# A change to a kernel

A Trainium2 kernel in Tile. Each change is traced through the code before it is run; then its result is given, and at the end why.

## The inputs

From the reference program:

~~~python
D_MODEL = 1024
BATCH = 1
SEQ = 1024
DEPTH = 1
PLE_DIM = 256
N_HEADS = 8
N_KV = 2
HPG = N_HEADS // N_KV
HEAD_DIM = 64
ROT_DIM = HEAD_DIM // 4
ROPE_THETA = 500000.0
CMP_BLOCK = 32
CMP_STRIDE = 16
CMP_HIDDEN = 128
SEL_BLOCK = 64
SEL_TOPK = 16
WINDOW = 512
Q_BLOCK = 128
CONV_CH = 512
CONV_WIDTH = 31
FFN_DIM = 2816
FFN_CONV_WIDTH = 3
EPS = 1e-6
NEG = -1e30
FORCED_SCORE = 1e6
ATT_W = N_HEADS * HEAD_DIM
KV_W = N_KV * HEAD_DIM
IN_COLS = ATT_W + 6 * KV_W + 3 * N_HEADS + 2 * CONV_CH + 2 * D_MODEL
kernel_name = "hybrid_nsa_conformer_convffn_block"
_first_inputs = setup_inputs
_narrow_inputs = setup_inputs
~~~

The reference program's inputs, by name, type and shape:

~~~text
x: float32 [1, 1024, 1024]
p: float32 [1, 1, 1024, 256]
positions: int32 [1, 1024]
norm_mix_g: float32 [1, 1024]
w_in: float32 [1, 1024, 4376]
pe_k: float32 [1, 32, 64]
pe_v: float32 [1, 32, 64]
cmp_k_w1: float32 [1, 2048, 128]
cmp_k_w2: float32 [1, 128, 64]
cmp_v_w1: float32 [1, 2048, 128]
cmp_v_w2: float32 [1, 128, 64]
conv_dw_w: float32 [1, 31, 1, 512]
conv_dw_b: float32 [1, 512]
conv_ln_g: float32 [1, 512]
conv_ln_b: float32 [1, 512]
w_a: float32 [1, 512, 1024]
w_b: float32 [1, 512, 1024]
w_o: float32 [1, 1024, 1024]
norm_ffn_g: float32 [1, 1024]
w_up: float32 [1, 1024, 5632]
ffn_dw_w: float32 [1, 3, 1, 5632]
ffn_dw_b: float32 [1, 5632]
w_down: float32 [1, 2816, 1024]
norm_ple_g: float32 [1, 1024]
w_ple_gate: float32 [1, 1024, 1024]
w_ple_proj: float32 [1, 256, 1024]
norm_final_g: float32 [1024]
~~~

## The kernel

This version passes the check below. Parts that the changes do not touch are left out, as marked.

~~~python
from contextlib import ExitStack
import numpy as np
import concourse.bass as bass
import concourse.tile as tile
from concourse import mybir
from concourse._compat import with_exitstack
F32 = mybir.dt.float32
F32R = mybir.dt.float32r
BF16 = mybir.dt.bfloat16
I32 = mybir.dt.int32
AF = mybir.ActivationFunctionType
OP = mybir.AluOpType
AX = mybir.AxisListType
P = 128
T = 1024
D = 1024
KD = D // P
NCH = T // P
FFN = 2816
# ... lines 20 to 45 left out
def block_kernel(ctx, tc, xT, pT, pos, par_d, w_in, ck1, ck2, cv1, cv2, w_a, w_b, w_o, w_up, w_down,
                 w_pg, w_pp, outT):
    nc = tc.nc
    sb = ctx.enter_context(tc.tile_pool(name="sb", bufs=1))
    dr = ctx.enter_context(tc.tile_pool(name="dr", bufs=1, space=bass.MemoryType.DRAM))
    BUFS = {"sums": 3, "nm": 4, "rr": 3, "H": 4, "M": 4}
    count = [0]
    pools, where = {}, {}
    def open_pool(name, side=None, **bufs):
        pool = tc.tile_pool(name=name, bufs=1, side=side, reuse_waits="tile")
        pools[name] = pool, pool.__enter__(), bufs
        where.update({tag: pools[name][1] for tag in bufs})
        BUFS.update(bufs)
    def close_pool(*names):
        for name in names:
            pool, tiles, bufs = pools.pop(name)
            pool.__exit__(None, None, None)
            for tag in [tag for tag in bufs if where[tag] is tiles]:
                del where[tag]
# ... lines 65 to 74 stand in the diff
        if psum[0] is not None:
            psum[0].__exit__(None, None, None)
        psum[0] = tc.tile_pool(name="ps", bufs=1, space=bass.MemoryType.PSUM, reuse_waits="tile")
        psum[1] = psum[0].__enter__()
        PB.clear()
        PB.update(banks)
    def ps(tag, shape):
        count[0] += 1
        return psum[1].tile(shape, F32, name=f"ps{tag}_{count[0]}", tag="ps" + tag, bufs=PB[tag])
    conv_ps = tc.tile_pool(name="conv_ps", bufs=1, space=bass.MemoryType.PSUM, reuse_waits="tile")
    conv_banks = conv_ps.__enter__()
    psum_banks(A=2, PT=1, F=1)
    def f(ap):
        return ap.bitcast(F32)
    HALF = [slice(0, 512), slice(512, 1024)]
    def split_w(raw, shape, hi_tag="wh", lo_tag="wl", eng=nc.gpsimd):
        hi = t(hi_tag, shape, F32R)
        lo = t(lo_tag, shape, F32R)
        nc.scalar.activation(hi, raw, AF.Copy)
        eng.tensor_tensor(lo, raw, f(hi), op=OP.subtract)
        return hi, lo
    def load_w(src, shape, hi_tag="wh", lo_tag="wl", raw_tag="raw", eng=nc.gpsimd):
        raw = t(raw_tag, shape)
        nc.sync.dma_start(raw, src)
        return split_w(raw, shape, hi_tag, lo_tag, eng)
# ... lines 100 to 103 left out
    def product(pz, w, xh, xl, o=0):
        n = len(xh)
        for k in range(n):
            hi, lo = w[0][:, k, o:o + P], w[1][:, k, o:o + P]
            for s in HALF:
                nc.tensor.matmul(pz[:, s], hi, xh[k][:, s], start=k == 0, stop=False)
                nc.tensor.matmul(pz[:, s], hi, xl[k][:, s], start=False, stop=False)
            for s in HALF:
                nc.tensor.matmul(pz[:, s], lo, xh[k][:, s], start=False, stop=k == n - 1)
    def wcols(w, c0, n, k0=0, k1=KD):
        return w[k0 * P:k1 * P, c0:c0 + n].rearrange("(k p) c -> p k c", p=P)
    par = sb.tile([P, N_PAR], F32, name="par")
    nc.sync.dma_start(par, par_d)
    ident = sb.tile([P, P], F32, name="ident")
    nc.gpsimd.memset(ident, 0.0)
    nc.gpsimd.affine_select(out=ident, in_=ident, pattern=[[-1, P]], compare_op=OP.not_equal, fill=1.0,
# ... lines 120 to 126 stand in the diff
    nc.vector.memset(mhalf, -0.5)
    def rstd_part(sqs, c0, n, tag0="F", tag="PT"):
        cs, s = slice(c0, c0 + n), slice(c0 * P, (c0 + n) * P)
        pt = ps(tag0, [P, n])
        for c in range(n):
            for i, sq in enumerate(sqs):
                nc.tensor.matmul(pt[:, c:c + 1], sq[:, c * P:(c + 1) * P], ones, start=i == 0,
                                 stop=i + 1 == len(sqs))
        first = nc.vector.tensor_scalar(rT[:, cs], pt, 1.0 / D, EPS, op0=OP.mult, op1=OP.add)
        mark = nc.gpsimd.tensor_tensor(rT[:, cs], rT[:, cs], mhalf[:, cs], op=OP.pow)
        pr = ps(tag, [P, n * P])
        for c in range(n):
            nc.tensor.matmul(pr[:, c * P:(c + 1) * P], rT[:, c0 + c:c0 + c + 1].to_broadcast([P, P]), ident,
                             start=True, stop=True)
        return [first, mark, nc.scalar.activation(Rs[:, s], pr, AF.Copy)]
    def rstd(sq, *tags):
        return rstd_part([sq[0]], 0, 4, *tags) + rstd_part([sq[1]], 4, 4, *tags)
    def queued_after(*marks):
        st = ExitStack()
        for m in marks:
            st.enter_context(tc.issue_after(m.ins))
        return st
    def split_gain(j, src, goff, uh, ul):
        g = par[:, goff + j:goff + j + 1]
        hi = nc.scalar.activation(uh, src, AF.Copy, scale=g)
        return hi, nc.vector.scalar_tensor_tensor(ul, src, g, f(uh), op0=OP.mult, op1=OP.subtract)
    def add_sq_half(j, src, sq, hf, eng):
        if j == 0:
            nc.scalar.activation(sq[hf], src[:, HALF[hf]], AF.Square)
        else:
            s = t("PW", [P, 512])
            nc.scalar.activation(s, src[:, HALF[hf]], AF.Square)
            eng.tensor_tensor(sq[hf], sq[hf], s, op=OP.add)
    def new_sq():
        return [t("PW", [P, 512]) for _ in range(2)]
    def add_sq(j, src, sq, *engs):
        for hf in range(2):
            add_sq_half(j, src, sq, hf, engs[hf % len(engs)])
    uh, ul = [], []
    for k in range(KD):
        uh.append(t("U1" if k < 4 else "U2", [P, T], F32R))
        ul.append(t("U1" if k < 4 else "U2", [P, T], F32R))
    sq = new_sq()
    xts, split_marks = [], []
    w_first = load_w(wcols(w_in, C_GLU, P), [P, KD, P])
    for k in range(KD):
        xt = t("H" if k < 4 else "M", [P, T])
        for s in HALF if k < 2 else [slice(0, T)]:
            nc.sync.dma_start(xt[:, s], xT[k * P:(k + 1) * P, s])
            marks = split_gain(k, xt[:, s], O_GMIX, uh[k][:, s], ul[k][:, s])
        xts.append(xt)
        split_marks.append(marks)
        if k == 5:
            w_second = load_w(wcols(w_in, C_GLU + 512, P), [P, KD, P])
# ... lines 181 to 185 left out
    rTh = sb.tile([P, NCH], F32, name="rTh")
    nc.vector.tensor_scalar(rTh, rT, 0.5, None, op0=OP.mult)
    scr = t("Q", [P, T])
    msk = sb.tile([P, 6, P], BF16, name="msk")
# ... lines 190 to 200 left out
    cmask = sb.tile([P, 120], BF16, name="cmask")
    nc.vector.tensor_copy(cmask, cms)
    valid = sb.tile([P, 1], F32, name="valid")
# ... lines 204 to 207 left out
    posi = sb.tile([P, NP], I32, name="posi")
# ... lines 209 to 212 left out
    posf = sb.tile([P, NP], F32, name="posf")
    nc.vector.tensor_copy(posf, posi)
    tg = t("PW", [P, 256])
# ... lines 216 to 218 left out
    cosT = sb.tile([P, NP, 8], F32, name="cosT")
    sinT = sb.tile([P, NP, 8], F32, name="sinT")
# ... lines 221 to 236 left out
    def rope(v, cos, sin, shape, e=nc.vector):
        n = int(np.prod(shape[1:]))
        tm = t("PW", [P, 4, 64])
# ... lines 240 to 248 left out
        lo = (slice(None),) * (len(shape) - 1) + (slice(0, 8),)
        hi = (slice(None),) * (len(shape) - 1) + (slice(8, 16),)
        x1, x2 = v[lo], v[hi]
        e.tensor_tensor(tm[0], x1, cos, op=OP.mult)
        e.tensor_tensor(tm[1], x2, sin, op=OP.mult)
        e.tensor_tensor(tm[2], x2, cos, op=OP.mult)
        e.tensor_tensor(tm[3], x1, sin, op=OP.mult)
        e.tensor_tensor(x1, tm[0], tm[1], op=OP.subtract)
        e.tensor_tensor(x2, tm[2], tm[3], op=OP.add)
    def z_tile(*w):
        pz = ps("A", [P, T])
# ... lines 260 to 262 left out
    def bg(n):
        for _ in range(min(n, len(pending))):
            pending.pop(0)()
# ... lines 266 to 269 left out
    def conv(j, y):
# ... lines 271 to 275 left out
        acc[j] = t("H", [P, T])
        nc.scalar.activation(acc[j], a, AF.Copy)
    cmp_w = {}
    def compress_w(name, w1, tag, ope, h8):
        if h8 == 0:
            cmp_w[name] = [], t("PW", [P, 640])
        ws, kt = cmp_w[name]
        raw = t("M", [P, 8, P])
        nc.sync.dma_start(raw, w1.rearrange("(j p) h -> p j h", p=P)[:, h8 * 8:(h8 + 1) * 8, :])
        ws.append(split_w(raw, [P, 8, P], tag, tag))
        pe = par[:, ope + h8 * 8:ope + h8 * 8 + 8]
        nc.gpsimd.tensor_tensor(raw, raw, pe[:, :, None].to_broadcast([P, 8, P]), op=OP.mult)
        nc.vector.tensor_reduce(kt[:, h8 * 128:(h8 + 1) * 128], raw.rearrange("p j h -> p h j"), AX.X, OP.add)
    W1 = (("k", ck1, "V", O_PEK), ("v", cv1, "K", O_PEV))
    def times_r(dst, pz, early):
        if early:
            nc.scalar.activation(dst, pz, AF.Copy)
            nc.vector.tensor_tensor(dst, dst, Rs, op=OP.mult)
        else:
            nc.vector.tensor_tensor(dst, pz, Rs, op=OP.mult)
    for j in range(4):
        wa = w_first if j == 0 else load_w(wcols(w_in, C_GLU + j * P, P), [P, KD, P])
        pa = z_tile(*wa)
        ya = t("Q", [P, T])
        times_r(ya, pa, j == 0)
        wb = load_w(wcols(w_in, C_GLU + 512 + j * P, P), [P, KD, P]) if j else w_second
        pb = z_tile(*wb)
        yb = t("Q", [P, T])
        times_r(yb, pb, j == 0)
        nc.scalar.activation(yb, yb, AF.Tanh, scale=0.5)
        y = t("PS", [P, T])
        nc.vector.scalar_tensor_tensor(y, yb, 1.0, ya, op0=OP.add, op1=OP.mult)
        conv_y.append(y)
# ... lines 309 to 312 left out
    def ln_half(hf):
        nt = [t("PS", [P, 2, CONV_CH]) for _ in range(2)]
        st = []
        def one(c):
            n = nt[c // 2][:, c % 2, :]
            pt = ps("PT", [P, CONV_CH])
# ... lines 319 to 330 left out
        def back(j):
            pt = ps("PT", [P, 512])
            for c in range(4):
                nc.tensor.transpose(pt[:, c * P:(c + 1) * P], nt[c // 2][:, c % 2, j * P:(j + 1) * P], ident)
            v = t("PW", [P, 512])
            nc.scalar.activation(v, pt, AF.Identity, scale=par[:, O_LG + j:O_LG + j + 1],
                                 bias=par[:, O_LB + j:O_LB + j + 1])
            th = t("PW", [P, 512])
            nc.scalar.activation(th, v, AF.Tanh, scale=0.5)
            nc.vector.scalar_tensor_tensor(v, th, 1.0, v, op0=OP.add, op1=OP.mult)
            nc.sync.dma_start(c_d[j * P:(j + 1) * P, hf * 512:(hf + 1) * 512], v)
        for c in range(4):
            pending.append(lambda c=c: one(c))
        for j in range(4):
            pending.append(lambda j=j: back(j))
    ln_half(0)
    ln_half(1)
    ga_d = dr.tile([D, T], F32, name="ga_d")
    gb_d = dr.tile([D, T], F32, name="gb_d")
    kcmp = sb.tile([P, 2, 64], F32R, name="kcmp")
    vcmp = sb.tile([64, 2, P], F32R, name="vcmp")
    def compress_in(col0):
        pz = z_tile(*load_w(wcols(w_in, col0, P), [P, KD, P]))
        zr = t("Q", [P, T])
        nc.vector.tensor_tensor(zr, pz, Rs, op=OP.mult)
        zv = zr.rearrange("p (m two) -> p two m", two=2)
        x32 = t("M", [P, 2, 512])
        for pr in range(2):
            for g in range(2):
                nc.scalar.activation(x32[pr * 64:(pr + 1) * 64, g, :], zv[g * 64:(g + 1) * 64, pr, :], AF.Copy)
        return x32
    def compress_hidden(x32, tag, wk, bank):
        xh, xl = split_w(x32, [P, 2, 512], tag, tag)
        ws, kt = wk
        pbias = ps("PT", [P, 1])
        phid = ps(bank, [P, N_CMP, 2])
        for j in range(16):
            hi, lo = ws[j // 8]
# ... lines 369 to 375 left out
    def compress(hidden, w2s):
        h1s, ss, w2ts, kvs, pos_ = [], [], [], [], []
        for (phid, pbias, kt), w2 in zip(hidden, w2s):
            h1s.append(kt[:, 128:254].rearrange("p (n g) -> p n g", g=2))
            ss.append(kt[:, 256:382].rearrange("p (n g) -> p n g", g=2))
            w2ts.append(kt[:, 384:448])
            kvs.append(kt[0:64, 512:640].rearrange("p (g d) -> p g d", d=64))
            nc.sync.dma_start(w2ts[-1], w2)
            nc.gpsimd.memset(kvs[-1], 0.0)
        for (phid, pbias, kt), h1, s in zip(hidden, h1s, ss):
# ... lines 386 to 389 left out
        for h1, s in zip(h1s, ss):
            nc.gpsimd.tensor_scalar(s, s, 0.044715, 1.0, op0=OP.mult, op1=OP.add)
            nc.gpsimd.tensor_tensor(s, s, h1, op=OP.mult)
        for h1, s in zip(h1s, ss):
# ... lines 394 to 396 left out
        for h1, w2t, kv in zip(h1s, w2ts, kvs):
            po = ps("PT", [64, 2, 64])
# ... lines 399 to 406 left out
        pk = ps("PT", [P, 2, 64])
        kd = t("PW", [64, 2, 2, 64])
# ... lines 409 to 416 left out
    for j in range(NGA):
        pz = z_tile(*load_w(wcols(w_in, C_GA + j * P, P), [P, KD, P]))
        g_t = t("M", [P, T])
        nc.vector.tensor_tensor(g_t, pz, Rs, op=OP.mult)
        nc.scalar.activation(g_t, g_t, AF.Tanh, scale=0.5)
# ... lines 422 to 427 left out
    psum_banks(PT=2, O=2, F=2)
    gates = sb.tile([P, NCH, 24], F32, name="gates")
    def token_cols(c0, n, tags, evac, nbg=0):
        hs = [load_w(wcols(w_in, c0, n, h * 4, h * 4 + 4), [P, 4, n], *tags) for h in range(2)]
        for c in range(NCH):
            pz = ps("F" if c % 2 else "O", [P, n])
            for k in range(KD):
                wh, wl = hs[k // 4]
                cs = slice(c * P, (c + 1) * P)
# ... lines 437 to 440 left out
    def kv_branch(br, c0, n, tags):
# ... lines 442 to 444 left out
        def evac(c, pz):
# ... lines 446 to 453 left out
            cs = slice(h4 * 4, h4 * 4 + 4)
# ... lines 455 to 464 left out
                pk = ps("PT", [P, 512])
# ... lines 466 to 475 left out
    for g in range(2):
# ... lines 477 to 482 left out
        token_cols(C_Q + g * 256, 256, (("wh", "wl"), ("Q", "PT"))[g], evac_q, 1)
    first_gate = load_w(wcols(w_in, C_GA + NGA * P, P), [P, KD, P])
# ... lines 485 to 488 left out
    psum_banks(S=2, PT=2, O=2, F=2)
    nc.vector.tensor_scalar(gates[:, 0, 0:8], gates[:, 0, 0:8], valid, None, op0=OP.mult)
    oT = [t("H", [P, T]) for _ in range(4)]
# ... lines 492 to 494 left out
    def later(n, fn):
        delayed.setdefault(clock[0] + n, []).append(fn)
    def tick():
        for fn in delayed.pop(clock[0], []):
# ... lines 499 to 501 left out
    def other_matmuls():
        tiles = [(C_GA, j, ga_d) for j in range(NGA, KD)] + [(C_GB, j, gb_d) for j in range(KD)]
        nxt = first_gate
        crs = []
        def c_load():
            j = len(crs)
            cr = t("M" if j % 2 else "raw", [P, T])
            nc.sync.dma_start(cr, c_d[j * P:(j + 1) * P, :])
            crs.append(cr)
        ch, cl = [], []
        def c_split():
            j = len(ch)
            hi, lo = t("U1", [P, T], F32R), t("U1", [P, T], F32R)
            ch.append(hi)
            cl.append(lo)
# ... lines 517 to 522 left out
        for n, (_, j, dst) in enumerate(tiles):
            w = nxt
            for hf in range(2):
                if hf == 0 and n + 1 < len(tiles):
                    jn = tiles[n + 1][0] + tiles[n + 1][1] * P
                    nxt = load_w(wcols(w_in, jn, P), [P, KD, P])
                elif hf == 0:
                    c_load()
                    nxt = load_w(wcols(w_b, 0, 256, 0, 4), [P, 4, 256])
                    c_load()
                pz = ps("F", [P, 512])
                s = slice(hf * 512, (hf + 1) * 512)
                for k in range(KD):
                    for i, (wa, ua) in enumerate(((w[0], uh), (w[0], ul), (w[1], uh))):
# ... lines 537 to 542 left out
                def out(j=j, s=s, pz=pz, dst=dst):
                    g_t = t("M", [P, 512])
                    nc.vector.tensor_tensor(g_t, pz, Rs[:, s], op=OP.mult)
                    def out2():
                        nc.scalar.activation(g_t, g_t, AF.Tanh, scale=0.5)
                        nc.sync.dma_start(dst[j * P:(j + 1) * P, s], g_t)
# ... lines 549 to 551 left out
        for j in range(KD):
            if j % 2 == 0:
                w = nxt
                if j + 2 < KD:
                    nxt = load_w(wcols(w_b, (j + 2) * P, 256, 0, 4), [P, 4, 256])
            b = t("U2", [P, T])
            tb.append(b)
            o = slice((j % 2) * P, (j % 2 + 1) * P)
            for hf in range(2):
                s = slice(hf * 512, (hf + 1) * 512)
                g_t = t("M", [P, 512])
                nc.sync.dma_start(g_t, gb_d[j * P:(j + 1) * P, s])
                pz = ps("F", [P, 512])
                for k in range(4):
                    for i, (wa, ca) in enumerate(((w[0], ch), (w[0], cl), (w[1], ch))):
# ... lines 567 to 570 left out
                nc.vector.scalar_tensor_tensor(b[:, s], g_t, 1.0, pz, op0=OP.add, op1=OP.mult)
# ... lines 572 to 587 left out
    def q_load(c, g):
        qr = t("M", [P, 4, 2, 64])
# ... lines 590 to 593 left out
    def q_prep(c, g):
        qr = Qs[c, g]
        pq = ps("PT", [P, 4, P])
        for h in range(4):
            nc.tensor.transpose(pq[:, h, :], qr[:, h].rearrange("p a d -> p (a d)"), ident)
        Q = Qs[c, g] = t("Q", [P, 4, 2, P], F32R)
        nc.scalar.activation(Q[:, :, 0, :], pq, AF.Copy)
        nc.vector.tensor_tensor(Q[:, :, 1, :], pq, f(Q[:, :, 0, :]), op=OP.subtract)
    def score_steps(c, g, pair):
        steps = []
        for b, br in ((1, "sel"), (2, "win")):
            runs = runs_of(br, c)
            W = len(blocks_of(br, c)) * P
            st = {}
            def step(a, r, br=br, b=b, runs=runs, W=W, st=st):
                Q, K = Qs[c, g], kst[br, g]
                h = 2 * pair + a
                if r == 0:
                    if a == 0:
                        st["sums"] = t("sums", [P, 2])
                    st["p"] = probs[c, g, br, h] = t("PS", [P, T]) if br == "sel" else t("PW", [P, 640])
                    st["nm"] = t("nm", [P, 2])
                p, nm, sums = st["p"], st["nm"], st["sums"]
                i0, n, o, m0 = runs[r]
                pS = ps("S", [P, 512])
                for v in range(2):
                    nc.tensor.matmul(pS[:, :n * P], Q[:, h, v, :], K[:, i0 * P:(i0 + n) * P], start=v == 0,
# ... lines 621 to 627 left out
                def ex():
                    nc.scalar.activation(p[:, :W], p[:, :W], AF.Exp, bias=nm[:, r:r + 1], scale=-1.0,
                                         accum_out=sums[:, a:a + 1])
                later(1, ex)
                if a == 1:
                    def norm():
                        rr = t("rr", [P, 2])
                        nc.vector.reciprocal(rr, sums)
                        for x in range(2):
                            y = probs[c, g, br, 2 * pair + x]
                            i = b * 8 + g * 4 + 2 * pair + x
                            nc.gpsimd.tensor_scalar(y[:, :W], y[:, :W], rr[:, x:x + 1], gates[:, c, i:i + 1],
                                                    op0=OP.mult, op1=OP.mult)
                    later(2, norm)
            for a in range(2):
                for r in range(len(runs)):
                    steps.append(lambda a=a, r=r, step=step: step(a, r))
        return steps
    def cmp_scores(c, g):
        Q = Qs[c, g]
        pS = ps("S", [P, 4, 64])
        for h in range(4):
            for v in range(2):
                nc.tensor.matmul(pS[:, h, :], Q[:, h, v, :], kcmp[:, g, :], start=v == 0, stop=v == 1)
        p = pcs[c, g] = t("M", [P, 4, 64])
# ... lines 653 to 655 left out
        nc.vector.tensor_reduce(nm, p, AX.X, OP.max)
        nc.gpsimd.tensor_tensor(p, p, nm[:, :, None].to_broadcast([P, 4, 64]), op=OP.subtract)
        def b1():
            nc.scalar.activation(p, p, AF.Exp)
        def b2():
            nc.vector.tensor_reduce(sums, p, AX.X, OP.add)
# ... lines 662 to 666 left out
        later(1, b1)
        later(2, b2)
    def cmp_out(c, g):
        pc = pcs[c, g]
        pT_ = ps("PT", [P, 4, P])
        for h in range(4):
            nc.tensor.transpose(pT_[0:64, h, :], pc[:, h, :], ident)
        pt = t("PT", [P, 2, 4, P], F32R)
        nc.scalar.activation(pt[0:64, 0], pT_[0:64], AF.Copy)
        nc.vector.tensor_tensor(pt[0:64, 1], pT_[0:64], f(pt[0:64, 0]), op=OP.subtract)
        def pv():
            pO = pOs[c, g] = ps("O", [P, 4, P])
# ... lines 679 to 681 left out
    def out_steps(c, g, pair):
        todo = [(br, i, kb) for br in ("sel", "win") for i, kb in enumerate(blocks_of(br, c))]
        cols = slice(2 * pair, 2 * pair + 2)
        def step(n):
# ... lines 686 to 688 left out
            pT_ = ps("PT", [P, 2, 2, P])
            for x, (br, i, kb) in enumerate(two):
                for a in range(2):
                    nc.tensor.transpose(pT_[:, x, a, :], probs[c, g, br, 2 * pair + a][:, i * P:(i + 1) * P], ident)
            pt = t("PT", [P, 2, 2, 2, P], F32R)
# ... lines 694 to 696 left out
            def pv():
                pO = pOs[c, g]
                for x, (br, i, kb) in enumerate(two):
# ... lines 700 to 706 left out
        return [lambda n=n: step(n) for n in range(0, len(todo), 2)]
    def flush(c, g):
        pO = pOs[c, g]
        tm = t("M", [64, 4, P])
# ... lines 711 to 759 left out
    psum_banks(A=2, PT=2, O=1, F=1)
    def half_k(j, xh, xl, w):
        pz = ps("A", [P, T])
        product(pz, w, xh, xl, (j % 2) * P)
        return pz
    oh, ol = [], []
    for k in range(4):
        hi, lo = t("K", [P, T], F32R), t("M" if k < 2 else "V", [P, T], F32R)
        nc.scalar.activation(hi, oT[k], AF.Copy)
        nc.vector.tensor_tensor(lo, oT[k], f(hi), op=OP.subtract)
        oh.append(hi)
# ... lines 771 to 780 stand in the diff
        nc.gpsimd.tensor_tensor(g_t, g_t, tb[j], op=OP.add)
        hi, lo = t(mtags[2 * j], [P, T], F32R), t(mtags[2 * j + 1], [P, T], F32R)
        nc.scalar.activation(hi, g_t, AF.Copy, scale=0.5)
        nc.vector.scalar_tensor_tensor(lo, g_t, 0.5, f(hi), op0=OP.mult, op1=OP.subtract)
        mh.append(hi)
        ml.append(lo)
# ... lines 787 to 793 stand in the diff
    a_d = dr.tile([FFN, T], F32, name="a_d")
    g_d = dr.tile([FFN, T], F32, name="g_d")
    N1, N2 = HALF
    ops = {}
    def op_hi(name, src):
        o = t(name, [P, 2, 512], F32R)
        nc.scalar.activation(o[:, 0, :], src, AF.Copy)
        return o
    def op_lo(o, src, eng=nc.vector):
        return eng.tensor_tensor(o[:, 1, :], src, f(o[:, 0, :]), op=OP.subtract)
    def x_op(name, src):
        o = op_hi(name, src)
        op_lo(o, src)
        ops.setdefault(name, []).append(o)
    def normed(j, s, pr):
        g = par[:, O_GFFN + j:O_GFFN + j + 1]
        nc.vector.scalar_tensor_tensor(xs[j][:, s], xs[j][:, s], g, pr, op0=OP.mult, op1=OP.mult)
    def rs_sum(sqs, c0):
        pt = ps("X", [P, 4])
        for c in range(4):
            for i, sq in enumerate(sqs):
                nc.tensor.matmul(pt[:, c:c + 1], sq[:, c * P:(c + 1) * P], ones, start=i == 0, stop=i + 1 == len(sqs))
        nc.vector.tensor_scalar(rT[:, c0:c0 + 4], pt, 1.0 / D, EPS, op0=OP.mult, op1=OP.add)
        nc.gpsimd.tensor_tensor(rT[:, c0:c0 + 4], rT[:, c0:c0 + 4], mhalf[:, c0:c0 + 4], op=OP.pow)
    def rs_row(c0):
        pr = ps("R", [P, 512])
        for c in range(4):
            nc.tensor.matmul(pr[:, c * P:(c + 1) * P], rT[:, c0 + c:c0 + c + 1].to_broadcast([P, P]), ident,
                             start=True, stop=True)
        return pr
    rw, W, sraw = {}, {}, {}
    def up_raw(c):
        rw[c] = t(f"r{c % 2}", [P, KD, P]), t(f"r{c % 2}", [P, KD, P])
        nc.sync.dma_start(rw[c][0], wcols(w_up, c * P, P))
        nc.sync.dma_start(rw[c][1], wcols(w_up, (NF + c) * P, P))
        fa, fg = [r.rearrange("p k c -> p (k c)") for r in rw[c]]
        rw[c] = {"A11": fa[:, N1], "A12": fa[:, N2], "A21": fg[:, N1], "A22": fg[:, N2]}
    def up_sum(name, c):
        r = rw[c]
        if name == "S4":
            o = sraw[c, "S2"]
            nc.vector.tensor_tensor(o, r["A12"], o, op=OP.subtract)
        else:
            o = ps("X", [P, 512])
            x, y, op = {"S1": (r["A21"], r["A22"], OP.add), "S3": (r["A11"], r["A21"], OP.subtract),
                        "S2": (sraw.get((c, "S1")), r["A11"], OP.subtract)}[name]
            nc.vector.tensor_tensor(o, x, y, op=op)
        sraw[c, name] = o
    def up_hi(name, c):
        W[c, name] = op_hi(name, sraw[c, name] if name[0] == "S" else rw[c][name])
    def up_lo(name, c):
        if name[0] == "S":
            op_lo(W[c, name], sraw[c, name])
        else:
            op_lo(W[c, name], rw[c][name], nc.gpsimd)
    def up_w(name, c):
        if name[0] == "S":
            up_sum(name, c)
        up_hi(name, c)
        up_lo(name, c)
    xs = [t("H" if j < 4 else "M", [P, T]) for j in range(KD)]
    last_sq = []
# ... lines 856 to 862 stand in the diff
            for k in range(KD):
                mm3(pz, w[0][:, k, :], w[1][:, k, :], mh[k][:, s], ml[k][:, s], k == 0, k == KD - 1)
            nc.vector.tensor_tensor(ht, ht, pz, op=OP.add)
            nc.sync.dma_start(h_d[j * P:(j + 1) * P, s], ht)
            if j == 0:
                nc.scalar.activation(sq, ht, AF.Square)
            else:
                x2 = t("PW", [P, 512])
                nc.scalar.activation(x2, ht, AF.Square)
                if j < KD - 1:
                    to = sq if j < KD - 2 else t("PW", [P, 512])
                    nc.vector.tensor_tensor(to, sq, x2, op=OP.add)
                    sq = to
            if hf == 0 and j == 5:
                up_raw(0)
            if hf == 1 and j == 0:
                up_w("A11", 0)
                up_w("A12", 0)
            if hf == 1 and j == 1:
                rs_sum(last_sq, 0)
                pr = rs_row(0)
                for i in range(KD):
                    normed(i, N1, pr)
# ... lines 886 to 892 stand in the diff
        ph.append(hi)
        pl.append(lo)
    pws = [load_w(wcols(w_pp, 0, 512, 0, 2), [P, 2, 512])]
    def up_product(pz, w, x, first, last):
        w = w.rearrange("p a (k c) -> p a k c", c=P)
        for k in range(4):
# ... lines 899 to 903 left out
    def P1(c):
        B[c, 1] = ps("B1", [P, 512])
        up_product(B[c, 1], W[c, "A11"], ops["B11"], True, False)
    def P5(c):
        B[c, 3] = ps("B3", [P, 512])
        up_product(B[c, 3], W[c, "S1"], ops["T1"], True, False)
    def P6(c):
        B[c, 2] = ps("B2", [P, 512])
        up_product(B[c, 2], W[c, "S2"], ops["T2"], True, False)
    def P2(c):
        up_product(B[c, 1], W[c, "A12"], ops["B21"], False, True)
    def P7(c):
        up_product(B[c, 2], W[c, "S3"], ops["T3"], False, False)
    def P4(c):
        up_product(B[c, 2], W[c, "A22"], ops["T4"], False, True)
    def P3(c):
        up_product(B[c, 3], W[c, "S4"], ops["B22"], False, True)
    def first_tap(c, g):
        cc = c + NF * g
        a = conv_a[c, g] = t("M", [P, T])
        nc.scalar.activation(a, z[c, g], AF.Identity, scale=par[:, O_FW + 3 * cc + 2:O_FW + 3 * cc + 3],
                             bias=par[:, O_FB + cc:O_FB + cc + 1])
    def tap(c, g, i):
        a, v, w = conv_a[c, g], z[c, g], O_FW + 3 * (c + NF * g) + 2 - i
        nc.vector.scalar_tensor_tensor(a[:, i:], v[:, :T - i], par[:, w:w + 1], a[:, i:], op0=OP.mult, op1=OP.add)
        if i == 2:
            nc.sync.dma_start((g_d if g else a_d)[c * P:(c + 1) * P, :], a)
    def add(out, x, y):
# ... lines 932 to 938 stand in the diff
        more = c + 1 < NF
        late = c > 0
        if k == 0:
            P6(c)
            if late:
                if more:
                    up_sum("S1", c + 1)
                    up_hi("S1", c + 1)
                tap(c - 1, 1, 1)
                if more:
                    up_lo("S1", c + 1)
        elif k == 1:
            z[c, 0], z[c, 1] = t("H", [P, T]), t("H", [P, T])
            P2(c) if late else None
            add(z[c, 0][:, N2], zs1[c], B[c, 2])
            if late:
                if more:
                    up_sum("S2", c + 1)
                    up_hi("S2", c + 1)
                first_tap(c - 1, 0)
                if more:
                    up_lo("S2", c + 1)
        elif k == 2:
            P7(c)
            nc.scalar.activation(z[c, 0][:, N1], B[c, 1], AF.Copy)
            if more:
                up_w("A12", c + 1)
            if late:
                tap(c - 1, 1, 2)
        elif k == 3:
            if more:
                P1(c + 1)
            add(z[c, 1][:, N2], zs1[c], B[c, 2])
            add(z[c, 1][:, N2], z[c, 1][:, N2], B[c, 3])
            if late and more:
                up_w("S3", c + 1)
        elif k == 4:
            P4(c)
            if more:
                get_s1(c + 1)
            if c + 2 < NF:
                up_w("A11", c + 2)
            if late:
                tap(c - 1, 0, 1)
        elif k == 5:
            P3(c)
            add(z[c, 1][:, N1], zs1[c], B[c, 2])
            if more:
                up_w("A22", c + 1)
            if late:
                tap(c - 1, 0, 2)
        else:
            if more:
                P5(c + 1)
            add(z[c, 0][:, N2], z[c, 0][:, N2], B[c, 3])
            if late and more:
                up_w("S4", c + 1)
            first_tap(c, 1)
            if c + 3 < NF:
# ... lines 998 to 1009 stand in the diff
        def two():
            nc.gpsimd.tensor_tensor(a, a, g_t, op=OP.mult)
        def three():
            nc.scalar.activation(hi, a, AF.Copy, scale=0.5)
            nc.vector.scalar_tensor_tensor(lo, a, 0.5, f(hi), op0=OP.mult, op1=OP.subtract)
        return (hi, lo), [one, two, three]
    with tc.manual_schedule(engines={nc.tensor.engine, nc.scalar.engine, nc.vector.engine, nc.gpsimd.engine}):
        pzs = {}
        def p_mm(j):
            pzs[j] = ps("A", [P, T])
            product(pzs[j], pws[j // 4], ph, pl, (j % 4) * P)
        def p_out(j):
            for s in HALF:
                o = t("PW", [P, 512])
                nc.scalar.activation(o, pzs[j][:, s], AF.Copy)
                nc.sync.dma_start(pp_d[j * P:(j + 1) * P, s], o)
# ... lines 1026 to 1103 stand in the diff
        extras = {(0, 0): [L(up_w, "A11", 1), L(t4, 0), L(t4, 1)],
                  (0, 1): [L(t4_lo, 0), L(t4, 2), L(t4_lo, 1)], (0, 2): [L(t4, 3), L(t4_lo, 2), L(t4_lo, 3)],
                  (0, 3): [L(b22, 0), L(b22, 1), L(b22_lo, 0), L(b22, 2), L(b22_lo, 1)],
                  (0, 4): [L(b22, 3), L(b22_lo, 2), L(b22_lo, 3), L(up_w, "S1", 1)],
                  (0, 5): [L(up_w, "S2", 1)], (0, 6): [L(up_w, "S3", 1), L(up_w, "S4", 1)]}
# ... lines 1109 to 1126 stand in the diff
        c = NF - 1
        tap(c, 1, 1)
        first_tap(c, 0)
# ... lines 1130 to 1178 stand in the diff
    vl = [t("X", [P, T], F32R) for j in range(KD)]
    for pieces in passes:
        for j in range(KD):
            down(ws, prev[1], j, [tokens(piece) for piece in pieces])
            for piece in pieces:
                s = tokens(piece)
                split_gain(j, h[j][:, s], O_GPLE, vh[j][:, s], vl[j][:, s])
                x2 = t("PW", [P, piece[1] * P]) if j else sq3[piece]
# ... lines 1187 to 1189 left out
    def final(j, pieces):
        s = slice(pieces[0][0] * P, (pieces[-1][0] + pieces[-1][1]) * P)
        g = par[:, O_GFIN + j:O_GFIN + j + 1]
        nc.vector.scalar_tensor_tensor(h[j][:, s], h[j][:, s], g, Rs[:, s], op0=OP.mult, op1=OP.mult)
        nc.sync.dma_start(outT[j * P:(j + 1) * P, s], h[j][:, s])
    for pieces in passes:
# ... lines 1196 to 1202 stand in the diff
                nc.sync.dma_start(pp, pp_d[j * P:(j + 1) * P, s])
                pz = ps("A", [P, m])
                for k in range(KD):
                    mm3(pz, w[0][:, k, :], w[1][:, k, :], vh[k][:, s], vl[k][:, s], k == 0, k == KD - 1)
                if j == 0 and piece[0] < 6:
                    rstd_part([sq3[piece]], *piece)
                elif j == 3 and piece == (4, 2):
                    rstd_part([sq3[6, 2]], 6, 2)
                g_t = t("g", [P, m])
                x2 = t("g", [P, m]) if j else sq4[piece]
                nc.vector.tensor_tensor(g_t, pz, Rs[:, s], op=OP.mult)
                nc.scalar.activation(g_t, g_t, AF.Tanh, scale=0.5)
                nc.vector.scalar_tensor_tensor(g_t, g_t, 1.0, pp, op0=OP.add, op1=OP.mult)
                mark = nc.vector.scalar_tensor_tensor(h[j][:, s], g_t, 0.5, h[j][:, s], op0=OP.mult, op1=OP.add)
                nc.scalar.activation(x2, h[j][:, s], AF.Square)
                if 0 < j < KD - 1:
                    nc.vector.tensor_tensor(sq4[piece], sq4[piece], x2, op=OP.add)
                if j == KD - 1:
                    rstd_part([sq4[piece], x2], *piece)
            if pieces is passes[1]:
                with queued_after(mark):
                    final(j, passes[0])
# ... lines 1225 to 1231 stand in the diff
    import concourse.bacc as _bacc
    from concourse.bass_utils import run_bass_kernel_spmd as _run
    def cols(v):
        return np.asarray(v).reshape(-1, P).T
    def taps(w, k):
        w = np.asarray(w).reshape(k, -1, P)
# ... lines 1238 to 1242 left out
    ins = [("xT", np.asarray(x)[0].T), ("pT", np.asarray(p)[0, 0].T), ("pos", np.asarray(positions)[0]),
           ("par", packed), ("w_in", w_in[0]), ("ck1", cmp_k_w1[0]), ("ck2", cmp_k_w2[0]),
           ("cv1", cmp_v_w1[0]), ("cv2", cmp_v_w2[0]), ("w_a", w_a[0]), ("w_b", w_b[0]), ("w_o", w_o[0]),
           ("w_up", w_up[0]), ("w_down", w_down[0]), ("w_pg", w_ple_gate[0]), ("w_pp", w_ple_proj[0])]
    nc = _bacc.Bacc("TRN2", target_bir_lowering=False, num_devices=1)
    arrays, args = {}, []
    for name, a in ins:
        a = np.ascontiguousarray(a)
        arrays[f"in_{name}"] = a
        args.append(nc.dram_tensor(f"in_{name}", a.shape, mybir.dt.from_np(a.dtype), kind="ExternalInput").ap())
    args.append(nc.dram_tensor("outT", (D, T), F32, kind="ExternalOutput").ap())
# ... lines 1254 to 1257 left out
~~~

## The check

Each version is built for the chip and then run in the instruction-level simulator with its race detector on. The run must end, and the outputs must be finite and agree with the reference within bounds. A version can fail by a data race, a semaphore race, a deadlock, NaN or inf, wrong values, a read of memory that it has not written, or a refusal by the build. The simulator fills memory that was never written with NaN and refuses most reads of bytes that still belong to an earlier tile. Tile gives a tile its slot at its first write; tiles of one tag take their slots in the order in which the code first writes them, while other ready work may be reordered; a deadlock over slots is found when the kernel is built.

## Change 1, to the kernel above

~~~diff
--- before.py
+++ after.py
@@ -65,10 +65,11 @@
     def t(tag, shape, dt=F32):
         count[0] += 1
         return where.get(tag, sb).tile(shape, dt, name=f"{tag}_{count[0]}", tag=tag, bufs=BUFS.get(tag, 1))
-    open_pool("a1", U1=8, PS=4, Q=2, PT=2)
+    open_pool("wp", raw=2, PW=4, wh=2, wl=2)
+    open_pool("a1", U1=8, PS=4, Q=2, PT=2, Rs=1)
     open_pool("a4", "right", V=4)
     open_pool("a3", "right", U2=8)
-    open_pool("a2", "right", K=4, raw=2, PW=4, wh=2, wl=2)
+    open_pool("a2", "right", K=4)
     PB = {}
     psum = [None, None]
     def psum_banks(**banks):
@@ -120,7 +121,7 @@
                             base=0, channel_multiplier=1)
     ones = sb.tile([P, 1], F32, name="ones")
     nc.vector.memset(ones, 1.0)
-    Rs = sb.tile([P, T], F32, name="Rs")
+    Rs = t("Rs", [P, T])
     rT = sb.tile([P, NCH], F32, name="rT")
     rTs = sb.tile([P, NCH], F32, name="rTs")
     mhalf = sb.tile([P, NCH], F32, name="mhalf")
@@ -771,10 +772,15 @@
         ol.append(lo)
     mtags = ["PS"] * 4 + ["Q"] * 2 + ["PT"] * 2 + ["U1"] * 8
     mh, ml = [], []
+    first_wo = []
     for j in range(KD):
         if j % 2 == 0:
             w = load_w(wcols(w_a, j * P, 256, 0, 4), [P, 4, 256])
+        if j == KD - 2:
+            first_wo.append(load_w(wcols(w_o, 0, P), [P, KD, P]))
         pz = half_k(j, oh, ol, w)
+        if j == KD - 1:
+            first_wo.append(load_w(wcols(w_o, P, P), [P, KD, P]))
         g_t = t("M", [P, T])
         nc.sync.dma_start(g_t, ga_d[j * P:(j + 1) * P, :])
         nc.vector.scalar_tensor_tensor(g_t, g_t, 1.0, pz, op0=OP.add, op1=OP.mult)
@@ -787,7 +793,7 @@
     close_pool("a2", "a3", "a4")
     open_pool("bw", "right", r0=2, A11=1, A12=1)
     open_pool("x1", "right", B11=4, B21=4)
-    open_pool("a2", "right", K=4, raw=2, PW=4, wh=2, wl=2)
+    open_pool("a2", "right", K=4)
     psum_banks(A=2, R=1, Q=1, X=2)
     h_d = dr.tile([D, T], F32, name="h_d")
     pp_d = dr.tile([D, T], F32, name="pp_d")
@@ -856,7 +862,7 @@
     for hf, s in enumerate(HALF):
         sq = ps("Q", [P, 512])
         for j in range(KD):
-            w = load_w(wcols(w_o, j * P, P), [P, KD, P])
+            w = first_wo.pop(0) if first_wo else load_w(wcols(w_o, j * P, P), [P, KD, P])
             ht = xs[j][:, s]
             nc.sync.dma_start(ht, xT[j * P:(j + 1) * P, s])
             pz = ps("A", [P, 512])
@@ -886,7 +892,7 @@
                     x_op("B11" if i < 4 else "B21", xs[i][:, N1])
         last_sq = [sq, x2]
     close_pool("a1")
-    open_pool("b1", T1=4, T2=4, S1=1, S2=1, S3=1, S4=1, A22=1, r1=2, s1=2)
+    open_pool("b1", T1=4, T2=4, T3=4, S1=1, S2=1, S3=1, S4=1, A22=1)
     ph, pl = [], []
     for k in range(2):
         hi, lo = load_w(pT[k * P:(k + 1) * P, :], [P, T], "K", "K")
@@ -932,7 +938,7 @@
         nc.vector.tensor_tensor(out, x, y, op=OP.add)
     zs1 = {}
     def get_s1(c):
-        zs1[c] = t("s1", [P, 512])
+        zs1[c] = t("PW", [P, 512])
         nc.scalar.activation(zs1[c], B[c, 1], AF.Copy)
     prod, slots = {1: P1, 2: P2, 3: P3, 4: P4, 5: P5, 6: P6, 7: P7}, 7
     def slot(c, k, extra):
@@ -998,12 +1004,12 @@
                 up_raw(c + 3)
         for e in extra:
             e()
-    def hidden(c, tags):
+    def hidden(c, tags, eng=nc.sync):
         tf, tth, tfs = tags
         a, g_t, th = t(tf, [P, T]), t(tf, [P, T]), t(tth, [P, T])
         hi, lo = t(tfs, [P, T], F32R), t(tfs, [P, T], F32R)
-        nc.sync.dma_start(g_t, g_d[c * P:(c + 1) * P, :])
-        nc.sync.dma_start(a, a_d[c * P:(c + 1) * P, :])
+        eng.dma_start(g_t, g_d[c * P:(c + 1) * P, :])
+        eng.dma_start(a, a_d[c * P:(c + 1) * P, :])
         def one():
             nc.scalar.activation(th, g_t, AF.Tanh, scale=0.5)
             nc.vector.scalar_tensor_tensor(a, th, 1.0, a, op0=OP.add, op1=OP.mult)
@@ -1026,78 +1032,82 @@
         p_mm(0)
         for name in ("S1", "S2"):
             up_w(name, 0)
+        rs_sum(last_sq, 4)
         pws.append(load_w(wcols(w_pp, 512, 512, 0, 2), [P, 2, 512]))
-        up_raw(1)
         p_mm(1)
-        rs_sum(last_sq, 4)
-        up_hi("A22", 0)
+        pr = rs_row(4)
+        p_out(0)
         up_w("S3", 0)
-        p_out(0)
         up_w("S4", 0)
-        op_lo(W[0, "A22"], rw[0]["A22"])
         p_mm(2)
-        pr = rs_row(4)
         p_out(1)
-        p_mm(3)
         def t1_raw(i):
+            normed(i, N2, pr)
             t1[i] = ps("X", [P, 512])
             nc.vector.tensor_tensor(t1[i], xs[i][:, N2], xs[i][:, N1], op=OP.subtract)
-        def x_hi(name, src):
-            ops.setdefault(name, []).append(op_hi(name, src))
-        t1 = {}
-        normed(0, N2, pr)
-        t1_raw(0)
-        x_hi("T1", t1[0])
-        for i in range(4):
-            if i < 3:
-                normed(i + 1, N2, pr)
-                t1_raw(i + 1)
-                x_hi("T1", t1[i + 1])
+            x_hi("T1", t1[i])
+        def t1_lo(i):
             op_lo(ops["T1"][i], t1[i])
-            if i == 1:
-                p_out(2)
-                p_mm(4)
-        p_out(3)
-        p_mm(5)
+        def x_hi(name, src, tag=None):
+            ops.setdefault(name, []).append(op_hi(tag or name, src))
         def t2_raw(i):
             x1, x2 = xs[i], xs[i + 4]
             normed(i + 4, N2, pr)
             nc.vector.tensor_tensor(x1[:, N2], x2[:, N2], x1[:, N2], op=OP.subtract)
             nc.vector.tensor_tensor(x1[:, N1], x1[:, N2], x1[:, N1], op=OP.add)
             x_hi("T2", x1[:, N1])
+        def t2_lo(i):
+            op_lo(ops["T2"][i], xs[i][:, N1])
+        t1 = {}
+        t1_raw(0)
+        t1_raw(1)
+        p_mm(3)
+        p_out(2)
+        t1_lo(0)
+        t1_raw(2)
+        t1_lo(1)
+        p_mm(4)
+        t1_raw(3)
+        p_out(3)
+        t1_lo(2)
+        t1_lo(3)
+        p_mm(5)
+        p_out(4)
         t2_raw(0)
-        for i in range(4):
-            if i < 3:
-                t2_raw(i + 1)
-            op_lo(ops["T2"][i], xs[i][:, N1])
-            if i == 1:
-                p_out(4)
-                p_mm(6)
-            if i == 3:
-                p_out(5)
-                p_mm(7)
-        up_raw(2)
+        t2_raw(1)
+        p_mm(6)
+        p_out(5)
+        t2_lo(0)
+        t2_raw(2)
+        t2_lo(1)
+        p_mm(7)
         p_out(6)
+        t2_raw(3)
+        t2_lo(2)
+        t2_lo(3)
         p_out(7)
+        up_hi("A22", 0)
+        op_lo(W[0, "A22"], rw[0]["A22"])
         close_pool("a2")
-        open_pool("b2", T3=4, T4=4, B22=4)
+        open_pool("b2", "right", r1=2, T4=2)
+        up_raw(1)
         psum_banks(B1=2, B2=2, B3=2, X=2)
-        P1(0)
-        get_s1(0)
-        P5(0)
-        P2(0)
-        late = []
         for i in range(4):
             x_hi("T3", xs[i][:, N2])
+        P1(0)
+        P5(0)
+        get_s1(0)
+        P2(0)
         for i in range(4):
             op_lo(ops["T3"][i], xs[i][:, N2])
+        up_raw(2)
         def t4(i):
             nc.vector.tensor_tensor(xs[i + 4][:, N1], xs[i + 4][:, N1], xs[i][:, N1], op=OP.subtract)
-            x_hi("T4", xs[i + 4][:, N1])
+            x_hi("T4", xs[i + 4][:, N1], ("T4", "T4", "raw", "raw")[i])
         def t4_lo(i):
             op_lo(ops["T4"][i], xs[i + 4][:, N1])
         def b22(i):
-            x_hi("B22", xs[i + 4][:, N2])
+            x_hi("B22", xs[i + 4][:, N2], ("wh", "wh", "wl", "wl")[i])
         def b22_lo(i):
             op_lo(ops["B22"][i], xs[i + 4][:, N2])
         L = lambda g, *v: lambda: g(*v)
@@ -1109,18 +1119,19 @@
         x0, x1 = NF - 1, NF - 2
         groups = [list(range(g0, min(g0 + FG, NF))) for g0 in range(0, NF, FG)]
         first_fs, first_ws, steps = [], [], []
-        def first_hidden(c):
-            fs, st = hidden(c, ("T1", "S1", "B11"))
+        def first_hidden(c, *tags):
+            fs, st = hidden(c, tags)
             first_fs.append(fs)
             steps.extend(st)
         def step(n):
             for _ in range(n):
                 steps.pop(0)()
-        def first_down(c):
-            first_ws.append(load_w(w_down[c * P:(c + 1) * P, :], [P, D], "T2", "T2", "r0"))
-        extras.update({(x0, 0): [L(first_hidden, 0), L(step, 1)], (x0, 1): [L(first_hidden, 1), L(step, 1), L(first_down, 0)],
-                       (x0, 2): [L(step, 1)], (x0, 3): [L(step, 1)], (x0, 4): [L(first_down, 1)],
-                       (x0, 5): [L(step, 1)], (x0, 6): [L(step, 1)]})
+        def first_down(c, eng):
+            first_ws.append(load_w(w_down[c * P:(c + 1) * P, :], [P, D], "T2", "T2", "T1", eng))
+        extras.update({(x1, 3): [L(first_hidden, 0, "r0", "A11", "B11")], (x1, 4): [L(step, 1)], (x1, 5): [L(step, 1)],
+                       (x1, 6): [L(step, 1), L(first_hidden, 1, "T1", "S1", "B11")],
+                       (x0, 1): [L(step, 1), L(first_down, 0, nc.vector)], (x0, 3): [L(step, 1)],
+                       (x0, 4): [L(first_down, 1, nc.vector)], (x0, 5): [L(step, 1)]})
         for c in range(NF):
             for k in range(slots):
                 slot(c, k, extras.get((c, k), []))
@@ -1130,49 +1141,70 @@
         tap(c, 1, 2)
         tap(c, 0, 1)
         tap(c, 0, 2)
-    psum_banks(O=8)
-    h = []
-    for j in range(KD):
-        h.append(t("H" if j < 4 else "M", [P, T]))
-        nc.sync.dma_start(h[j], h_d[j * P:(j + 1) * P, :])
-    def down_weights(cs, *tags):
-        return [load_w(w_down[c * P:(c + 1) * P, :], [P, D], *tags) for c in cs]
-    def down(ws, fs, j, parts):
-        js = slice(j * P, (j + 1) * P)
-        pds = [ps("O", [P, s.stop - s.start]) for s in parts]
-        n = len(ws)
-        for i in range(n):
+        psum_banks(O=8)
+        h = [None] * KD
+        def down_mm(ws, fs, j, parts):
+            js = slice(j * P, (j + 1) * P)
+            pds = [ps("O", [P, s.stop - s.start]) for s in parts]
+            n = len(ws)
+            for i in range(n):
+                for s, pd in zip(parts, pds):
+                    nc.tensor.matmul(pd, ws[i][0][:, js], fs[i][0][:, s], start=i == 0, stop=False)
+                    nc.tensor.matmul(pd, ws[i][0][:, js], fs[i][1][:, s], start=False, stop=False)
+                for s, pd in zip(parts, pds):
+                    nc.tensor.matmul(pd, ws[i][1][:, js], fs[i][0][:, s], start=False, stop=i == n - 1)
+            return pds
+        def down_add(pds, j, parts):
             for s, pd in zip(parts, pds):
-                nc.tensor.matmul(pd, ws[i][0][:, js], fs[i][0][:, s], start=i == 0, stop=False)
-                nc.tensor.matmul(pd, ws[i][0][:, js], fs[i][1][:, s], start=False, stop=False)
-            for s, pd in zip(parts, pds):
-                nc.tensor.matmul(pd, ws[i][1][:, js], fs[i][0][:, s], start=False, stop=i == n - 1)
-        for s, pd in zip(parts, pds):
-            nc.vector.tensor_tensor(h[j][:, s], h[j][:, s], pd, op=OP.add)
-    for j in range(KD):
-        down(first_ws, first_fs, j, HALF)
-    close_pool("x1", "bw", "b2", "b1")
-    open_pool("c1", "right", F=4, PW=4, g=2)
-    open_pool("c2", X=16, fs=8, dw=6, th=1, raw=2)
-    def all_hidden(cs):
-        out = []
-        for c in cs:
-            fs, steps = hidden(c, ("F", "th", "fs"))
-            for s in steps:
-                s()
-            out.append(fs)
-        return out
-    for cs in groups[1:-1]:
-        fs = all_hidden(cs)
-        ws = down_weights(cs, "dw", "dw")
-        for j in range(KD):
-            down(ws, fs, j, HALF)
-    prev = groups[-1], all_hidden(groups[-1])
+                nc.vector.tensor_tensor(h[j][:, s], h[j][:, s], pd, op=OP.add)
+        def down(ws, fs, j, parts, early=lambda: None):
+            pds = down_mm(ws, fs, j, parts)
+            early()
+            down_add(pds, j, parts)
+        def next_group(cs, tags):
+            eng = nc.scalar if cs[0] == groups[1][0] else nc.sync
+            (fa, a), (fb, b) = [hidden(c, ("F", "th", "fs"), eng) for c in cs]
+            raws = [t("raw", [P, D]) for c in cs]
+            for c, raw in zip(cs, raws):
+                eng.dma_start(raw, w_down[c * P:(c + 1) * P, :])
+            ws = []
+            def weights(i):
+                ws.append(split_w(raws[i], [P, D], *tags[i]))
+            def both(*g):
+                return lambda: [x() for x in g]
+            steps = [a[0], both(a[1], b[0]), both(a[2], b[1]), lambda: weights(0), b[2], lambda: weights(1)]
+            return (fa, fb), ws, steps
+        fs, ws = first_fs, first_ws
+        order = (0, 1, 4, 5, 2, 3, 6, 7)
+        for g, cs in enumerate(groups[:-1]):
+            if g == 0:
+                for j in order:
+                    h[j] = t("M" if j in (4, 5, 6, 7) else "H", [P, T])
+                    nc.sync.dma_start(h[j], h_d[j * P:(j + 1) * P, :])
+            else:
+                nxt = next_group(groups[g + 1], (("X", "X"),) * 2 if g + 1 < len(groups) - 1 else (("dw", "dw"), ("g", "g")))
+            if g == 0:
+                for j in order[:4]:
+                    down(ws, fs, j, HALF)
+                pds = [down_mm(ws, fs, j, HALF) for j in order[4:]]
+                close_pool("b2", "x1", "bw", "b1")
+                open_pool("c1", "right", F=4, g=2)
+                open_pool("c2", X=16, fs=8, dw=2, th=1)
+                nxt = next_group(groups[1], (("X", "X"),) * 2)
+                for i, st in enumerate(nxt[2]):
+                    st()
+                    if i < 4:
+                        down_add(pds[i], order[4 + i], HALF)
+            else:
+                for i, j in enumerate(order):
+                    down(ws, fs, j, HALF, nxt[2][i] if i < len(nxt[2]) else lambda: None)
+            fs, ws = nxt[:2]
+        prev = groups[-1], fs
     passes = [[(0, 4), (4, 2)], [(6, 2)]]
     def tokens(piece):
         return slice(piece[0] * P, (piece[0] + piece[1]) * P)
     psum_banks(A=3, O=3, PT=1, F=1)
-    ws = down_weights(prev[0], "dw", "dw")
+    Rs = t("th", [P, T])
     sq3 = new_sq()
     sq3 = {(0, 4): sq3[0], (4, 2): sq3[1][:, 0:256], (6, 2): sq3[1][:, 256:512]}
     vh = [t("X", [P, T], F32R) for j in range(KD)]
@@ -1196,7 +1228,7 @@
         sq4 = {piece: t("PW", [P, piece[1] * P]) for piece in pieces}
         for j in range(KD):
             eng = nc.vector if pieces is passes[1] and j % 2 else nc.gpsimd
-            w = load_w(wcols(w_pg, j * P, P), [P, KD, P], "dw", "dw", eng=eng)
+            w = load_w(wcols(w_pg, j * P, P), [P, KD, P], eng=eng)
             for piece in pieces:
                 s, m = tokens(piece), piece[1] * P
                 pp = t("F", [P, m])
@@ -1225,7 +1257,7 @@
     for j in range(KD):
         final(j, passes[1])
     psum[0].__exit__(None, None, None)
-    close_pool("c1", "c2")
+    close_pool("c1", "c2", "wp")
 def kernel(x, p, positions, norm_mix_g, w_in, pe_k, pe_v, cmp_k_w1, cmp_k_w2, cmp_v_w1, cmp_v_w2, conv_dw_w,
            conv_dw_b, conv_ln_g, conv_ln_b, w_a, w_b, w_o, norm_ffn_g, w_up, ffn_dw_w, ffn_dw_b, w_down,
            norm_ple_g, w_ple_gate, w_ple_proj, norm_final_g):
~~~

### Trace

1. Hunks in order.
 - Pools: `raw`, `PW`, `wh`, `wl` move from `a2` to a new pool `wp`, opened on the left under `a1`. `a1` gains `Rs=1`, and `a2` keeps `K=4`.
 - `Rs` comes from `a1`.
 - `first_wo`: two `w_o` loads start in the `w_a` loop.
 - `a2` reopens with `K` only.
 - The `w_o` loop pops `first_wo`.
 - `b1` gains `T3=4` and loses `r1`, `s1`.
 - `get_s1` uses `PW`.
 - `hidden` takes a DMA engine.
 - The start of the up phase is reordered, with `b2` on the right (`r1=2, T4=2`). `T4` and `B22` operands partly use `raw`, `wh`, `wl`.
 - The first down group's tags and slots change.
 - The down phase enters the manual schedule, with `O=8` and `next_group`.
 - The last part uses `Rs = t("th", ...)`, default tags for `w_pg`, and closes `wp`.

2. Space. A `[P,1024]` F32 tile takes 4 KiB per partition. `wp` is raw 8.75 + PW 4×2.5 + wh 8.75 + wl 8.75 = 36.25 KiB, since `token_cols` loads `[P, 4, 280]` tiles into `raw`, `wh` and `wl`.
 - First phase: `a1` is 32+16+8+8+4 = 68 and the right side is 16+32+16 = 64, so 168.25 beside `sb`. Before, the same tiles were placed differently, with `Rs` in `sb`: equal.
 - Middle: 36.25 + 68 + `bw` 16 + `x1` 32 + `a2` 16 = 168.25. After `a1` closes, `b1` is 48+16+4 = 68: again 168.25. `b2` (8+8) replaces `K` (16).
 - Last: `c1` 16+8, `c2` 64+32+8+4, `wp` 36.25 = 168.25.

 No phase exceeds the first, which the passing code already fits.

3. Stack order. Left: `sb`, `wp`, `a1`, then `b1`, then `c2`. Right: `bw`, `x1`, `a2`, then `b2` in place of `a2`. `close_pool("b2", "x1", "bw", "b1")` pops the right side from its top and `b1` from the left top. The end closes `c2` before `wp`. Closes.

4. `first_wo`. At j=6 `w` takes one `wh` slot, and the `w_o` column 0 load takes the other, which w_a(4) held until `half_k(5)`. At j=7 the second load is written after `half_k(7)`, the last reader of w_a(6). The pops give columns 0 and P at hf=0, j=0 and 1, which is what those trips need.

5. Up-phase start, PSUM tags. Banks: A=2 tiles of two banks, R, Q, X=2.
 - X takes S1, S2, the `rs_sum` tile, then S3. S1 is free once the S2 sum is done. The `rs_sum` tile is free after its VectorE `tensor_scalar`, which precedes S3. S2 stays live until S4 writes it in place.
 - `t1_raw(0)` and `t1_raw(1)` fill X; `t1_lo(0)` precedes `t1_raw(2)`, and `t1_lo(1)` precedes `t1_raw(3)`.
 - `p_mm(2)` needs `p_out(0)`, `p_mm(3)` needs `p_out(1)`, and so on to `p_mm(7)`, which needs `p_out(5)`. Each is written earlier.

 Can the in-order engines block each other? Every slot waited on is freed by an instruction written before the waiter.

6. Values. `t1_raw(i)` now runs `normed(i, N2, pr)` first, for i=0..3, and `t2_raw(i)` norms i+4. T1 is taken before `t2_raw(i)` overwrites `xs[i]`. `t2_lo(i)` reads N1 after its final write and before any change. `x_hi` is defined before the first call of `t1_raw`. Closes.

7. `get_s1(0)` now follows `P5(0)` but still precedes `P2(0)`, so the ScalarE copy reads B1 with A11·B11 alone. `P2` accumulates into the same tile, so Tile makes it wait for that read; the Trainium skill's PSUM page allows a synchronised read in mid-group. `zs1` in `PW`: two are live at most, of 4, and `p_out`'s tiles are freed by their stores.

8. `raw`, `wh`, `wl` as operand homes. `t4(2)`, `t4(3)` take both `raw` slots; `b22` takes two `wh` and two `wl`. The earlier holders are `pws`, last read by `p_mm(7)`, already written. Does a later `load_w` need those slots while they live? `first_down` names "T2", "T2", "T1", and the next use of `raw` is `next_group`, after `P4(21)`. The operand appends stay in the order 0..3. Closes.

9. `r1` and `r0`. `up_raw(1)` goes into `b2` over the `K` memory, after `p_mm(7)`. `up_raw(2)` reuses r0 after A22's `op_lo`. H slots: z[0,0], first written at (0,1), and z[0,1], first written at (0,3), can take those of xs[0], xs[1], last read by `t4(0)` and `t4(1)` in (0,0).

10. First down group, with FFN/P = 22, x0=21, x1=20.
 - (20,3): the body writes `P1(21)` before the extra, freeing A11 and B11. r0 last held chunk 20, last read at (19,6). So `hidden(0)` gets r0×2, A11, B11×2.
 - (20,6): `P5(21)` frees T1 and S1 before `first_hidden(1)`, which takes T1×2, S1 and the other two B11.
 - (21,1), (21,4): the raw loads take the other two T1; T2 is free after `P6(21)` at (21,0), and four T2 serve two hi/lo pairs.
 - Steps: three for chunk 0 at (20,4..6), three for chunk 1 at (21,1), (21,3), (21,5). All six run.

11. Down, group 0. `O=8` single banks. Four `down` calls use eight banks, each freed by its `down_add`. The four held `pds` then fill all eight, and their adds come in the step loop. M and H for `h` come from conv and z tiles whose stores and last reads are written earlier. Does anything between need a ninth bank? `next_group` allocates no PSUM. Closes.

12. `next_group(groups[1])` issues loads from the ScalarE queue, in program order. Could such a load wait on a later ScalarE instruction? `F`, `raw` and the new pools wait on readers such as the held `down_mm`s. Those wait on VectorE adds for order[:4], whose `h` loads are on sync. None needs a later ScalarE instruction. `th` has one slot: `b[0]` follows `a[0]`, whose VectorE read frees it. `F=4` covers two chunks.

13. Middle and last trips. g=1..9: next loads first, then eight `down`s with six steps interleaved. `fs` 4+4 of 8; `X` 4+4 of 16; `raw` is freed by `split_w`. g=9 uses "dw" for chunk 20 and "g" for 21, two slots each. In the last passes `g_t` and `x2` need "g" only after every `down` of both passes, written before. `vh` and `vl` take 16 X after group 9's weights are done.

14. `Rs = t("th", ...)`. All `hidden` steps end earlier, so the single slot frees. The closures read the rebound name, and `rstd_part` writes each range before `g_t` and `final` read it. Between `a1`'s close and this line the printed code takes its norm from `pr`. The chunk-group constant is left out, but two-way unpacking agrees with `first_hidden` for 0 and 1.

15. Weighing: no fault found. The riskiest new access is the manual-order ScalarE load into reused pool memory while eight `O` banks are held. It closes on `for j in order[:4]: down(...)`, which frees those banks through adds fed from sync. What remains is a slot cycle in unseen builder behaviour. The forecast is a pass.

Verdict before the run: it passes the check (chance of passing: 77 in 100).

### Result

The version passed the check. It also gave the right result on a Trainium2 chip.

## Why change 1 passed

A near version deadlocked:

~~~text
DeadlockException: Deadlock detected!
Tile r0_1752_9106 (needed by I-9108, InstDMACopy from kernel.py::833) is waiting for a slot of tag 'r0' of pool 'bw' (bufs=2); all of that tag's slots are held by r0_1619_8347, r0_1620_8348.
Tile psX_1714_8892 (needed by I-8893, InstTensorTensor from kernel.py::1046) is waiting for a slot of tag 'psX' of pool 'ps' (bufs=2); all of that tag's slots are held by psX_1697_8816, psX_1712_8887.
Tile psA_1721_8922 (needed by I-8923, InstMatmult from kernel.py::110) is waiting for a slot of tag 'psA' of pool 'ps' (bufs=2); all of that tag's slots are held by psA_1709_8867, psA_1716_8896.
[cut]
~~~

From that version to this one:

~~~diff
--- before.py
+++ after.py
@@ -1039,4 +1039,5 @@
         p_out(0)
         up_w("S3", 0)
+        up_w("S4", 0)
         p_mm(2)
         p_out(1)
@@ -1071,5 +1072,4 @@
         t1_lo(2)
         t1_lo(3)
-        up_w("S4", 0)
         p_mm(5)
         p_out(4)
~~~

`X` has two PSUM slots. `up_sum("S4", 0)` allocates none: `o = sraw[c, "S2"]` reuses S2's tile, so that slot stays taken until S4's `up_lo` has read it. The version holds because `up_w("S4", 0)` stands before `t1_raw(0)` and `t1_raw(1)`. Both slots are then free for those two tiles, and `t1_lo(0)` and `t1_lo(1)` free them for the next two.

The near version puts `up_w("S4", 0)` after `t1_lo(3)`. Counting tile names back from the message gives psX_1697 as S2, psX_1712 as `t1_raw(0)` and psX_1714 as `t1_raw(1)`. The latter waits at I-8893, an InstTensorTensor. What would free a slot, `t1_lo(0)` or S4, comes later on VectorE, whose order `tc.manual_schedule` fixes.

The other waits likely follow. psA_1721 counts as `p_mm(4)`. It needs `p_out(2)`, which stands on ScalarE behind `x_hi("T1", t1[i])` of the stuck tile. r0_1752 counts as `up_raw(2)`, waiting for chunk 0's two raw tiles: S4 still has to read one, and A22's copy and subtract the other.

The rule comes from the message and the code: with a fixed engine order, a slot's release must not stand behind the write that waits for it. The passing version also ran right on the chip.

The trace in hindsight. The forecast was right. Step 5 decided it: "S2 stays live until S4 writes it in place", then the claim that every awaited slot is freed by an earlier instruction. That is true here, but the step never set S4's position against `t1_raw(1)`, and step 15 ranked another access as riskiest.

Step 8 is false in part: "The earlier holders are `pws`, last read by `p_mm(7)`". The products read the `wh` and `wl` tiles; the `raw` tiles are last read by `split_w`'s subtract. The conclusion stands.

Step 14 rested partly on the left-out chunk-group constant. The pass settles step 15's open doubt about a slot cycle.

To carry over. When instructions are reordered under `tc.manual_schedule`, list each tag's live tiles, including one reused in place such as S2 for S4, and check that every release stands before the write that needs the slot on the same engine.
